# A change to a kernel

A Trainium2 kernel in raw Bass. Each change is traced through the code before it is run; then its result is given, and at the end why.

## The inputs

From the reference program:

~~~python
D_MODEL = 1024
BATCH = 1
SEQ = 256
DEPTH = 2
DEC_BATCH = 1
DEC_SEQ = 32
PAST_LEN = 256
CHUNK = 64
N_EVEN = (DEPTH + 1) // 2
N_ODD = DEPTH // 2
NORM_EPS = 1e-6
CONV_W = 4
DA = 512
NB_A = 8
DBLK_A = DA // NB_A
LRU_C = 8.0
HB = 8
DHB = 64
DB = HB * DHB
N_PREV_CHUNKS = 8
BAND_PAST = N_PREV_CHUNKS * CHUNK
MAX_REL = 128
HC = 8
DK = 128
DV = 128
DCK = HC * DK
DCV = HC * DV
N_QKV = 2 * DCK + DCV
DELTA_CHUNK = 64
N_EXPERTS = 64
TOP_K = 8
N_GROUPS = 8
TOPK_GROUPS = 4
D_EXPERT = 256
D_SHARED = 256
ROUTE_SCALE = 2.5
IN0 = 2 * DA + 3 * DB
IN1 = N_QKV + DCV + 2 * HC
kernel_name = 'hybrid_streaming_encoder_step'
~~~

The reference program's inputs, by name, type and shape:

~~~text
x_prompt: float32 [1, 256, 1024]
x_sample: float32 [1, 32, 1024]
c_prompt: float32 [1, 1024]
c_sample: float32 [1, 1024]
cache_b_k: float32 [1, 1, 256, 8, 64]
cache_b_v: float32 [1, 1, 256, 8, 64]
state_a_conv: float32 [1, 1, 3, 512]
state_a_h: float32 [1, 1, 512]
state_c_conv: float32 [1, 1, 3, 3072]
state_c_S: float32 [1, 1, 8, 128, 128]
norm1_g: float32 [2, 1024]
norm2_g: float32 [2, 1024]
final_g: float32 [1024]
w_mod: float32 [2, 1024, 6144]
b_mod: float32 [2, 6144]
w_in0: float32 [1, 1024, 2560]
w_out0: float32 [1, 1024, 1024]
a_conv_w: float32 [1, 4, 512]
a_conv_b: float32 [1, 512]
a_w_r: float32 [1, 8, 64, 64]
a_b_r: float32 [1, 512]
a_w_i: float32 [1, 8, 64, 64]
a_b_i: float32 [1, 512]
a_lambda: float32 [1, 512]
b_rel_bias: float32 [1, 8, 257]
w_in1: float32 [1, 1024, 4112]
w_out1: float32 [1, 1024, 1024]
c_conv_w: float32 [1, 4, 3072]
c_A_log: float32 [1, 8]
c_dt_bias: float32 [1, 8]
c_norm_g: float32 [1, 128]
router_w: float32 [2, 1024, 64]
router_bias: float32 [2, 64]
e_w_gate: float32 [2, 64, 1024, 256]
e_w_up: float32 [2, 64, 1024, 256]
e_w_down: float32 [2, 64, 256, 1024]
s_w_gate: float32 [2, 1024, 256]
s_w_up: float32 [2, 1024, 256]
s_w_down: float32 [2, 256, 1024]
~~~

## The kernel

This version passes the check below. Parts that the changes do not touch are left out, as marked.

~~~python
import numpy as np
import concourse.bass as bass
from concourse import mybir
F32 = mybir.dt.float32
I32 = mybir.dt.int32
BF16 = mybir.dt.bfloat16
ALU = mybir.AluOpType
ACT = mybir.ActivationFunctionType
AX = mybir.AxisListType
D, NP_, NS, T = 1024, 256, 32, 288
KC = D // 128
GROUPS = [(0, NP_), (NP_, T)]
TILES = [(0, 128), (128, 128), (256, 32)]
CH, EPS = 128, 1e-6
HB, DHB, HC = 8, 64, 8
NE, EG, TOPK, DE = 64, 8, 8, 256
LIM = 4096
BACK = 3000.0
XPAD = NP_ + NS + 6
SEG = NP_ + 3
XW = XPAD - 3
UNIT = 2048
LEVELS = [1, 2, 4, 8, 16, 32, 64]
FIRST_BANKS = [(0, 1, 2, 3, 4, 5), (6, 7, 0, 1, 2, 3)]
LEV_N = [7, 7, 5]
STEP0 = [0, 14, 28]
PROD0 = [0, 12, 24]
MOD_AHEAD = 2
O_BANKS = [1, 4, 6]
STEPS = [(0, 0), (0, 1), (2, 0), (2, 1), (1, 0), (1, 1)]
N_FIXED = 2
KINDS = "SSCDBBDBBDBBBABBDBCBDBDBACBBBC"
ROWS = dict(S=(128,), A=(128,), B=(64, 64), C=(32,) * 4, D=(96, 32))
PLACE0 = dict(A=0, D=2, B=14, C=46, S=NE - N_FIXED)
def rounds():
    at, out = dict(PLACE0), []
    for kind in KINDS:
        out.append((at[kind], ROWS[kind]))
        at[kind] += len(ROWS[kind])
    assert at == dict(A=2, D=14, B=46, C=62, S=NE), at
    return out
def tiles_of(rows):
    w = min(rows)
    return w, [i for i, n in enumerate(rows) for _ in range(n // w)]
ROUNDS = rounds()
NR = len(ROUNDS)
ROUND_OF = {s0 + i: r for r, (s0, rows) in enumerate(ROUNDS) for i in range(len(rows))}
SS_BANK = [7, 7, 2, 7, 2]
ADD_BANKS = [6, 7, 4, 5, 4, 5, 6, 7]
SH_BANKS = [0, 1, 3]
CST_W = dict(ident=128, ones=128, tri=128, mask=7 * 128, before=128, lower=64, iota=T,
             slot=1, eps=2, pick=31, l2=2, fold=2)
SML_W = dict(cond=16, norms=40, bmod=96, aconv=16, aconvb=4, abr=4, abi=4, alam=4, ah0=4, astate=12,
             cconv=96, cstate=72, cnorm=1, alog=8, dtb=8, rb=128, router=1024, wab=128)
def places(widths):
    at, out = 0, {}
    for name, w in widths.items():
        out[name] = (at, at + w)
        at += w
    return out, at
CST, CST_N = places(CST_W)
CST["same"] = CST["ones"]
SML, SML_N = places(SML_W)
MOD_U, IN0_U, OUT0_U, IN1_U, OUT1_U = 24, 10, 4, 16, 4
MOD_B = MOD_U // 2
def moe_units(l):
    out = [("sh", l, 0, n) for n in range(3)]
    def gu(r):
        s0, n = ROUNDS[r][0], len(ROUNDS[r][1])
        return [("gu", l, s0 + i, q) for q in range(2) for i in range(n)]
    def dn(r):
        s0, n = ROUNDS[r][0], len(ROUNDS[r][1])
        return [("dn", l, s0 + i, 0) for i in range(n)]
# ... lines 74 to 79 left out
    return out + dn(NR - 1)
MOD_FIRST = 4
def in0_units():
    out = []
    for n in range(8):
        b = MOD_FIRST + n
        out += [("in", 0, n, 0), ("mod", 0, 2 * b, 0), ("mod", 0, 2 * b + 1, 0)]
    return out + [("in", 0, n, 0) for n in range(8, IN0_U)]
assert MOD_FIRST + 8 == MOD_B
UNITS = ([("mod", 0, n, 0) for n in range(2 * MOD_FIRST)] + in0_units()
         + [("mod", 1, n, 0) for n in range(MOD_U)] + [("out", 0, n, 0) for n in range(OUT0_U)] + moe_units(0)
         + [("in", 1, n, 0) for n in range(IN1_U)] + [("out", 1, n, 0) for n in range(OUT1_U)] + moe_units(1))
NU, NT = 6, 7
def slots_of(units):
    slot, nth, before, newest, loads, held = {}, {}, {}, [-1] * (NU + NT), [0] * (NU + NT), [None] * (NU + NT)
    for i, u in enumerate(units):
        s = min(range(NU + (NT if u[0] in ("sh", "gu", "dn") else 0)), key=lambda s: newest[s])
        newest[s] = i
        loads[s] += 1
        slot[u], nth[u], before[u] = s, loads[s], held[s]
        held[s] = u
    return slot, nth, before
SLOT, NTH, BEFORE = slots_of(UNITS)
SEMS = """ld_small ld_rest ld_att ld_state st_mix st_small st_out w_used mod_row mod_t cond lamn lame lam sq ss rms hs h
 proj_ps proj_ev v_ps v_ev pad conv hst gate_ps gate_e lru_a lru_w ya
 s_ps s_sm p_exp p_nrm pt_ps pt_sb pv_ps pv_sb out_ps out_x
 tm_ps tm_sb h2_st lg_ps zeroed score sct_ps mask picked cnt_ps pick_ps pick_sb perm perm_ps order mask_s
 rank_ps flag gate_parts sel tab_ps ig tab_e onehot
 shu_ps shu_sb shh shd_ps shd_x
 xg0 xg1 trx xta xtb up sg hd trh ht dn ya_e yb_e add_ps add_x
 ab_ps ab_act ab_sb ab_e gcum_ps gcum_e gdec
 padc cc cacc csilu lsq lss lrms qk_n gb_ps gb_e ldif lexp nmat kk_ps tk_ps tk_sb um
 y_ps y_sb z_ps xd u_ps batch ws_ps vn o_ps su_ps s_new o_sb osq oss on
 dve act passed""".split()
OVF = """over_w over_pe over_act over_dve""".split()
ARENA = 29400
TAIL = ARENA - NT * UNIT
def build(nc, t):
    sem = {n: nc.alloc_semaphore(n) for n in SEMS}
    for l in range(2):
        for n in OVF:
            sem[f"{n}{l}"] = nc.alloc_semaphore(f"{n}{l}")
    w_loaded = [nc.alloc_semaphore(f"w_loaded{u}") for u in range(NU + NT)]
    def sb(name, shape, dt=F32):
        return nc.alloc_sbuf_tensor(name, shape, dt)
    ring = sb("ring", [128, NU, UNIT])
    cst = sb("cst", [128, CST_N])
    sml = sb("sml", [128, SML_N])
    x = sb("x", [128, KC, T])
    h = sb("h", [128, KC, T])
    ycat = sb("ycat", [128, KC, T])
    rms = sb("rms", [128, T])
    idle = sb("idle", [128, 1])
    condT = sb("condT", [128, KC, 32])
    mod = sb("mod", [128, 2, 48, 2])
    scale1 = sb("scale1", [128, 2, 2, KC, 2])
    hst = sb("hst", [128, 4, 2])
    cst3 = sb("cst3", [128, 4, 2, 3])
    cc3 = sb("cc3", [128, 24, 2, 3])
# ... lines 139 to 142 left out
    ps = [nc.alloc_psum_tensor(f"ps{b}", [128, 512], F32) for b in range(8)]
    def C(name, p=128):
        return cst[0:p, CST[name][0]:CST[name][1]]
    def M(name, p=128):
        return sml[0:p, SML[name][0]:SML[name][1]]
    def carver(at):
        def carve(*dims):
            n = int(np.prod(dims))
            a = arena[:, at[0]:at[0] + n]
            at[0] += n
            assert at[0] <= ARENA, at[0]
            if len(dims) == 2:
                a = a.rearrange("p (a b) -> p a b", a=dims[0])
            if len(dims) == 3:
                a = a.rearrange("p (a b c) -> p a b c", a=dims[0], b=dims[1])
            return a
        return carve
    ident, ones = C("ident"), C("ones")
    place = [0]
    cv = carver(place)
    xpad, gaT, qT, kT = cv(4, XPAD), cv(4, T), cv(4, T), cv(4, T)
    ksT = cv(4, T)
    vtm, vcache = cv(3, 512), cv(2, 512)
    biasP0, biasP1, biasS = cv(HB, 128), cv(HB, 256), cv(HB, T)
    bdr, bdi = cv(4, 128), cv(4, 128)
    xc, rg, ig_, aa, tt_ = (cv(4, XW) for _ in range(5))
    hh = cv(4, XW)
    lamw = cv(8, 4)
    s_sb, mx, rsum = cv(2, T), cv(2, 2), cv(2, 1)
# ... lines 172 to 191 left out
    def att(t):
        P = TILES[t][1]
        return atm[:, t * 1024:t * 1024 + HC * P].rearrange("p (h i) -> p h i", h=HC)
    def four(buf, P):
        return buf[:, 0:4 * P].rearrange("p (h i) -> p h i", h=4)
# ... lines 197 to 225 left out
        def __init__(self, eng, own):
            self.eng, self.own, self.n = eng, own, {}
        def go(self, ins, name=None):
            name = name or self.own
            self.n[name] = self.n.get(name, 0) + 1
            ins.then_inc(sem[name], 1)
            self.last = name
        def __call__(self, ins, name=None):
            self.go(ins, name)
            self.eng.wait_ge(sem[self.last], self.n[self.last])
    def unit(u):
        s = SLOT[u]
        return ring[:, s, :] if s < NU else tail[:, s - NU, :]
    def wait_unit(eng, u):
        eng.wait_ge(w_loaded[SLOT[u]], 16 * NTH[u])
    with nc.Block() as block:
        @block.sync
        def _(sp):
# ... lines 244 to 258 left out
            def load(u, src):
                if BEFORE[u] is not None:
                    name, v = used(BEFORE[u])
                    sp.wait_ge(sem[name], v)
                if SLOT[u] >= NU and (BEFORE[u] is None or BEFORE[u][1] < u[1]):
                    sp.wait_ge(sem["out_ps"], 8 * u[1] + 1)
                    sp.wait_ge(sem["st_small" if u[1] else "st_mix"], 16 * (5 if u[1] else 4))
                sp.dma_start(unit(u), src).then_inc(w_loaded[SLOT[u]], 16)
            def moe_loads(l):
                W0 = l * (NE + 1) * 3
                expert = {}
                def of_rank(s):
                    return sp.value_load(order[0:1, l, s:s + 1], min_val=0, max_val=NE - 1)
                def weights(e, part):
                    return t["wexp"][bass.ds(e * 3 + (W0 + part), 1), :, :].rearrange("a p n -> p (a n)")
# ... lines 274 to 314 left out
            sp.wait_ge(sem["st_out"], 32)
            sp.wait_ge(sem["st_mix"], 16 * 4)
            sp.wait_ge(sem["st_small"], 16 * 5)
        @block.tensor
        def _(pe):
            mm = nc.tensor.matmul
            tr = nc.tensor.transpose
            def mod_unit(l, n, bank):
                b, q = n // 2, n % 2
                wait_unit(pe, ("mod", l, n, 0))
                for k in range(4):
                    last = mm(ps[bank][32 * k:32 * k + 32, :], condT[:, 4 * q + k, :],
                              unit(("mod", l, n, 0))[:, k * 512:(k + 1) * 512], start=(q == 0), stop=(q == 1),
                              tile_position=(0, 32 * k))
                last.then_inc(sem["w_used"], 1)
            def mod_turn(l, b, bank):
                pe.wait_ge(sem["mod_row"], MOD_B * l + b + 1)
                for q in range(4):
                    last = mm(ps[bank][:, (4 * b + q) * 2:(4 * b + q) * 2 + 2], modrow[:, b % 2, q * 128:(q + 1) * 128],
                              C("fold"), start=True, stop=True)
                last.then_inc(sem["mod_t"], 1)
            def sum_squares(k):
                for c in range(KC):
                    pe.wait_ge(sem["sq"], KC * k + c + 1)
                    last = mm(ps[SS_BANK[k]][:, 0:T], ones, h[:, c, :], start=(c == 0), stop=(c == KC - 1))
                last.then_inc(sem["ss"], 1)
            def halves(k, norm):
                if norm is not None:
                    pe.wait_ge(sem["h"], KC * norm + k + 1)
            def project(stage, l, tiles, base, rhs, rdy, norm=None, between=None, behind=None):
                for i in range(tiles):
# ... lines 346 to 350 left out
                    for k in range(KC):
# ... lines 352 to 354 left out
                        last = mm(ps[i % 4][:, 0:T], unit(n)[:, a * 128:(a + 1) * 128], rhs[:, k, :],
                                  start=(k == 0), stop=(k == KC - 1))
                    last.then_inc(sem["proj_ps" if rdy == "proj_ev" else "out_ps"], 1)
                    if behind is not None:
                        behind(i)
# ... lines 360 to 373 left out
            def mod0(n):
                b = MOD_FIRST + n
                pe.wait_ge(sem["mod_row"], b - 1)
                mod_unit(0, 2 * b, 4 + b % 2)
                mod_unit(0, 2 * b + 1, 4 + b % 2)
                if n:
                    mod_turn(0, b - 1, 7)
            def gate(i):
                g = i - 8
                if g < 0:
                    return
                if g == 0:
                    pe.wait_ge(sem["ld_att"], 16 * 9)
                    pe.wait_ge(sem["conv"], 1)
                else:
                    pe.wait_ge(sem["gate_e"], g)
                mm(ps[6][:, 0:XW], (bdr, bdi)[g // 4][:, g % 4, :], xc[:, g % 4, :], start=True, stop=True)\
                    .then_inc(sem["gate_ps"], 1)
            project("in", 0, 16, 0, h, "proj_ev", 0, mod0, gate)
            mod_turn(0, MOD_B - 1, 7)
            units = [(j, hd) for j in range(3) for hd in range(HB)]
            def scores(n):
                j, hd = units[n]
                t0, P = TILES[j]
                b, c = DHB * (hd % 2), hd // 2
                nk = (128, 256, T)[j]
                keys = ksT if j == 2 else kT
                if n >= 2:
                    pe.wait_ge(sem["s_sm"], n - 1)
                mm(ps[n % 2][0:P, 0:nk], qT[b:b + DHB, c, t0:t0 + P], keys[b:b + DHB, c, 0:nk],
                   start=True, stop=True).then_inc(sem["s_ps"], 1)
            pe.wait_ge(sem["proj_ev"], 16)
            scores(0)
            scores(1)
            pe.wait_ge(sem["gate_e"], 8)
            for kq in range(2):
                wait_unit(pe, ("in", 0, 8 + kq, 0))
                for j, (t0, P) in enumerate(TILES):
                    for k in range(4):
                        last = mm(ps[4 + j][0:P, :], h[:, kq * 4 + k, t0:t0 + P],
                                  unit(("in", 0, 8 + kq, 0))[:, k * 512:(k + 1) * 512],
                                  start=(kq == 0 and k == 0), stop=(kq == 1 and k == 3))
                last.then_inc(sem["v_ps"], 1)
            def mod1(u):
                if u >= 2 and u % 2 == 0:
                    pe.wait_ge(sem["mod_row"], MOD_B + u // 2)
                mod_unit(1, u, 3 if u < MOD_AHEAD else 6)
                if u >= 2 and u % 2 == 0:
                    mod_turn(1, u // 2 - 1, 7)
            for u in range(MOD_AHEAD):
                mod1(u)
            pe.wait_ge(sem["v_ev"], 1)
            for n, (j, hd) in enumerate(units):
                t0, P = TILES[j]
                if n + 2 < len(units):
                    scores(n + 2)
                kts = [(0, 128)] if j == 0 else [(0, 128), (1, 128)] if j == 1 else [(0, 128), (1, 128), (2, 32)]
                pe.wait_ge(sem["p_nrm"], n + 1)
                if n == 1:
                    pe.wait_ge(sem["mod_row"], MOD_B + 1)
                if n >= 2:
                    pe.wait_ge(sem["pt_sb"], n - 1)
                for kt, K in kts:
                    last = tr(ps[2 + n % 2][0:K, kt * 128:kt * 128 + P],
                              s_sb[0:P, n % 2, kt * 128:kt * 128 + K], ident[0:P, 0:P])
                last.then_inc(sem["pt_ps"], 1)
                if n + MOD_AHEAD < MOD_U:
                    mod1(n + MOD_AHEAD)
                pe.wait_ge(sem["pt_sb"], n + 1)
                if n >= 2:
                    pe.wait_ge(sem["pv_sb"], n - 1)
                c = hd // 2
                for kt, K in kts:
                    val = vcache if (j == 2 and kt < 2) else vtm
                    last = mm(ps[4 + n % 2][:, 0:P], val[0:K, kt, c * 128:(c + 1) * 128], pT[0:K, n % 2, kt, 0:P],
                              start=(kt == 0), stop=(kt == kts[-1][0]))
                last.then_inc(sem["pv_ps"], 1)
            mod_turn(1, MOD_B - 1, 7)
            pe.wait_ge(sem["ya"], 1)
            pe.wait_ge(sem["pv_sb"], len(units))
            project("out", 0, 8, 0, ycat, "out_x")
            def moe(l):
                B = NR * l
                for k in range(KC):
                    halves(k, 2 * l + 1)
                    rw = M("router")[:, l * 512 + k * 64:l * 512 + (k + 1) * 64]
                    last = mm(ps[6][0:NE, 0:T], rw, h[:, k, :], start=(k == 0), stop=(k == KC - 1))
                last.then_inc(sem["lg_ps"], 1)
                def to_rows(j):
                    t0, P = TILES[j]
                    for k in range(KC):
                        last = tr(ps[2 * j + k // 4][0:P, (k % 4) * 128:(k % 4 + 1) * 128], h[:, k, t0:t0 + P], ident)
                    last.then_inc(sem["tm_ps"], 1)
# ... lines 467 to 474 left out
                def shared_up(q, m):
                    if q == 0:
                        pe.wait_ge(sem["tm_sb"], 6 * l + m + 1)
                    wait_unit(pe, ("sh", l, 0, q))
                    w = unit(("sh", l, 0, q))
                    for k in range(4):
                        last = mm(ps[m][:, 0:T], w[:, k * 512 + m * 128:k * 512 + (m + 1) * 128], h[:, 4 * q + k, :],
                                  start=(q == 0 and k == 0), stop=(q == 1 and k == 3))
                    if q == 1 or m == 3:
                        last.then_inc(sem["shu_ps"], 1)
                def shared_down(c):
                    if c == 0:
                        pe.wait_ge(sem["shh"], 2 * (l + 1))
                        wait_unit(pe, ("sh", l, 0, 2))
                    if c >= 3:
                        pe.wait_ge(sem["shd_x"], 8 * l + c - 2)
                    w = unit(("sh", l, 0, 2))
                    for a in range(2):
                        last = mm(ps[SH_BANKS[c % 3]][:, 0:T], w[:, a * D + c * 128:a * D + (c + 1) * 128], shT[:, a, :],
                                  start=(a == 0), stop=(a == 1))
                    last.then_inc(sem["shd_ps"], 1)
                def table_of(r, what):
                    b, c = (6, 384 + 16 * r) if r < 3 else (3, 256)
                    s0, n = ROUNDS[r][0], len(ROUNDS[r][1])
                    for j, (t0, P) in enumerate(TILES):
                        if what == "rows":
                            last = mm(ps[b][:, c:c + 2], sel[0:P, r % 4, j, :], ids[0:P, j, :], start=(j == 0), stop=(j == 2))
                        else:
                            last = mm(ps[b][:, c + 2:c + 2 + 3 * n], sel[0:P, r % 4, j, :],
                                      gate3[0:P, j, 3 * s0:3 * (s0 + n)], start=(j == 0), stop=(j == 2))
                    return last
                def take(r):
                    p = r % 2
                    pe.wait_ge(sem[f"xg{p}"], 16 * (NR // 2 * l + r // 2 + 1))
                    if r >= 4:
                        pe.wait_ge(sem["add_x"], KC * (B + r - 4) + 6)
                    for k in range(KC):
                        last = tr(ps[4 + k // 4][:, (k % 4) * 128:(k % 4 + 1) * 128], xgb[:, p, k * 128:(k + 1) * 128], ident)
                    last.then_inc(sem["trx"], 1)
                def tile(w, i):
                    return slice(w * i, w * i + w), ({} if w == 128 else dict(tile_position=(0, w * i)))
                def up(r, q):
                    s0, rows = ROUNDS[r]
                    width, tiles = tiles_of(rows)
                    for i in range(len(rows)):
                        wait_unit(pe, ("gu", l, s0 + i, q))
                    for k in range(4):
                        for p, i in enumerate(tiles):
                            w, at = tile(width, p)
                            last = mm(ps[2][w, :], xgT[:, r % 2, 4 * q + k, w],
                                      unit(("gu", l, s0 + i, q))[:, k * 512:(k + 1) * 512],
                                      start=(q == 0 and k == 0), stop=(q == 1 and k == 3), **at)
                    last.then_inc(sem["up"], 1)
                def hidden(r):
                    pe.wait_ge(sem["hd"], B + r + 1)
                    pe.wait_ge(sem["tab_e"], (NR - 3) * l + min(r + 1, NR - 3))
                    for a in range(2):
                        last = tr(ps[3][:, a * 128:(a + 1) * 128], hid[:, a * 128:(a + 1) * 128], ident)
                    last.then_inc(sem["trh"], 1)
# ... lines 534 to 688 left out
            last.then_inc(sem["gcum_ps"], 1)
            pe.wait_ge(sem["proj_ev"], 48)
            for n in range(16):
                if n % 4 == 0:
# ... lines 693 to 769 left out
            def chunk(n):
                j, g = STEPS[n]
                t0, P = TILES[j]
                ob = ps[O_BANKS[n % 3]][:, 0:4 * P].rearrange("p (h i) -> p h i", h=4)
                return j, t0, P, sst[:, 1 if j == 2 else 0, :, :], ob, range(4 * g, 4 * g + 4)
            def from_state(n):
                j, t0, P, st, ob, hs = chunk(n)
                pe.wait_ge(sem["s_new"], n - 1)
                for a, hd in enumerate(hs):
                    last = mm(ps[3 * (n % 2)][0:P, a * 128:(a + 1) * 128], h[:, hd, t0:t0 + P], st[:, hd, :],
                              start=True, stop=True)
                last.then_inc(sem["ws_ps"], 1)
                if n >= 3:
                    pe.wait_ge(sem["o_sb"], n - 2)
                for a, hd in enumerate(hs):
                    mm(ob[:, a, :], st[:, hd, :], qf[:, hd, t0:t0 + P], start=(a == 0), stop=False)
# ... lines 786 to 804 left out
                pe.wait_ge(sem["on"], max(n - 2, 1))
                mm(ps[n % 4][:, 0:T], ident[0:8, n:n + 1].broadcast_to([8, 128]), lbuf[0:8, 0, 0:T],
                   start=True, stop=True).then_inc(sem["oss"], 1)
            pe.wait_ge(sem["on"], 10)
# ... lines 809 to 813 left out
        def _(act):
            A = nc.scalar.activation
            L = Chain(act, "act")
# ... lines 817 to 819 left out
            act.wait_ge(sem["ld_small"], 16)
            act.wait_ge(sem["pad"], 1)
            L(A(condT[:, :, 0:2], M("cond").rearrange("p (k g) -> p k g", g=2), ACT.Silu), "cond")
            act.wait_ge(sem["lamn"], 1)
            L(A(lamw[:, 1, :], lamw[:, 0, :], ACT.Exp), "lame")
            def warm(func):
                A(idle[:, 0:1], C("eps")[:, 0:1], func)
            def norm_root(k):
                if k:
                    warm(ACT.Sqrt)
                act.wait_ge(sem["ss"], k + 1)
                if k:
                    act.wait_ge(sem["h"], KC * k)
                L(A(rms[:, :], ps[SS_BANK[k]][:, 0:T], ACT.Sqrt, scale=1.0 / D, bias=C("eps")[:, 0:1]), "rms")
            def shift(k, l, which, c):
                act.wait_ge(sem["hs"], KC * k + c + 1)
                (a0, b0), (a1, b1) = GROUPS
                A(h[:, c, a0:b0], h[:, c, a0:b0], ACT.Identity, bias=mod[:, l, 24 * which + c, 0:1])
                A(h[:, c, a1:b1], h[:, c, a1:b1], ACT.Identity, bias=mod[:, l, 24 * which + c, 1:2]).then_inc(sem["h"], 1)
            def mod_rows(l, b, bank):
                act.wait_ge(sem["w_used"], MOD_U * l + 2 * (b + 1))
                if b >= 2:
                    act.wait_ge(sem["mod_t"], MOD_B * l + b - 1)
                A(modrow[:, b % 2, :], ps[bank][:, :], ACT.Copy).then_inc(sem["mod_row"], 1)
            for b in range(MOD_FIRST):
                mod_rows(0, b, b % 2)
# ... lines 846 to 850 left out
            act.dma_start(biasP1, t["biasP1"]).then_inc(sem["ld_att"], 16)
            act.dma_start(biasS[0:NS], t["biasS"]).then_inc(sem["ld_att"], 16)
            act.dma_start(ksT[:, :, 0:NP_], t["kcache"]).then_inc(sem["ld_att"], 16)
            act.dma_start(vcache, t["vcache"]).then_inc(sem["ld_att"], 16)
            act.wait_ge(sem["pad"], 2)
            for hf in range(2):
                for dst, src in ((bdr, t["wr"]), (bdi, t["wi"])):
                    act.dma_start(dst[64 * hf:64 * hf + 64, :, 64 * hf:64 * hf + 64],
                                  src[:, hf, :, :]).then_inc(sem["ld_att"], 16)
            for i in range(16):
                act.wait_ge(sem["proj_ps"], i + 1)
                src, c = ps[i % 4], i % 4
                if i < 4:
                    (A(xpad[:, c, 3:3 + NP_], src[:, 0:NP_], ACT.Copy))
                    A(xpad[:, c, SEG + 3:SEG + 3 + NS], src[:, NP_:T], ACT.Copy).then_inc(sem["proj_ev"], 1)
                elif i < 8:
                    A(gaT[:, c, :], src[:, 0:T], ACT.Copy).then_inc(sem["proj_ev"], 1)
                elif i < 12:
                    A(qT[:, c, :], src[:, 0:T], ACT.Copy).then_inc(sem["proj_ev"], 1)
                else:
                    (A(ksT[:, c, NP_:T], src[:, NP_:T], ACT.Copy))
                    A(kT[:, c, :], src[:, 0:T], ACT.Copy).then_inc(sem["proj_ev"], 1)
                if i >= 8:
                    g = i - 8
                    act.wait_ge(sem["gate_ps"], g + 1)
                    A((rg, ig_)[g // 4][:, g % 4, :], ps[6][:, 0:XW], ACT.Sigmoid,
                      bias=M("abr" if g < 4 else "abi")[:, g % 4:g % 4 + 1]).then_inc(sem["gate_e"], 1)
                if i % 2:
                    mod_rows(0, MOD_FIRST + i // 2, 4 + (MOD_FIRST + i // 2) % 2)
            act.wait_ge(sem["proj_ev"], 16)
            act.dma_start(t["k"], kT).then_inc(sem["st_mix"], 16)
            act.wait_ge(sem["gate_e"], 8)
            act.wait_ge(sem["lam"], 1)
            for c in range(4):
                A(aa[:, c, :], rg[:, c, :], ACT.Exp, scale=lamw[:, 6, c:c + 1])
            for c in range(4):
                ins = A(tt_[:, c, :], rg[:, c, :], ACT.Tanh, scale=lamw[:, 7, c:c + 1])
            ins.then_inc(sem["lru_a"], 1)
            act.wait_ge(sem["lru_w"], 1)
            A(rg[:, :, 0:T], rg[:, :, 0:T], ACT.Tanh, scale=0.7978845608028654).then_inc(sem["lru_a"], 1)
            A(tt_[:, :, :], tt_[:, :, :], ACT.Sqrt).then_inc(sem["lru_a"], 1)
            def softmax_exp(n):
                P, nk = TILES[n // 8][1], (128, 256, T)[n // 8]
                act.wait_ge(sem["s_sm"], n + 1)
                L.go(A(s_sb[0:P, n % 2, 0:nk], s_sb[0:P, n % 2, 0:nk], ACT.Exp, bias=mx[0:P, n % 2, 1:2],
                       accum_out=rsum[0:P, n % 2, :]), "p_exp")
            softmax_exp(0)
            for b in range(MOD_AHEAD // 2):
                mod_rows(1, b, 3)
            act.wait_ge(sem["v_ev"], 1)
            for j, (t0, P) in enumerate(TILES):
                act.dma_start(t["v"][t0:t0 + P, :], vtm[0:P, j, :]).then_inc(sem["st_mix"], 16)
            for n in range(24):
                j, hd = n // 8, n % 8
                t0, P = TILES[j]
                if n + 1 < 24:
                    softmax_exp(n + 1)
                act.wait_ge(sem["pt_ps"], n + 1)
                if n >= 2:
                    act.wait_ge(sem["pv_ps"], n - 1)
                kts = [(0, 128)] if j == 0 else [(0, 128), (1, 128)] if j == 1 else [(0, 128), (1, 128), (2, 32)]
                for kt, K in kts:
                    ins = A(pT[0:K, n % 2, kt, 0:P], ps[2 + n % 2][0:K, kt * 128:kt * 128 + P], ACT.Copy)
                    if kt == kts[-1][0]:
                        ins.then_inc(sem["pt_sb"], 1)
                if n % 2 and n + MOD_AHEAD < MOD_U:
                    mod_rows(1, (n + MOD_AHEAD) // 2, 6)
                act.wait_ge(sem["pv_ps"], n + 1)
                b = DHB * (hd % 2)
                A(ycat[b:b + DHB, 4 + hd // 2, t0:t0 + P], ps[4 + n % 2][b:b + DHB, 0:P], ACT.Copy)\
                    .then_inc(sem["pv_sb"], 1)
            def moe(l):
                B = NR * l
                warm(ACT.Sigmoid)
                act.wait_ge(sem["lg_ps"], l + 1)
                act.wait_ge(sem["st_mix"], 16 * 4)
                if l:
                    act.wait_ge(sem["st_small"], 16 * 5)
                L(A(scoreT[0:NE, 0:T], ps[6][0:NE, 0:T], ACT.Sigmoid), "score")
                for j, (t0, P) in enumerate(TILES):
                    act.wait_ge(sem["tm_ps"], 3 * l + j + 1)
                    for hf in range(2):
                        L(A(rows3[0:P, j, hf * 512:(hf + 1) * 512], ps[2 * j + hf][0:P, :], ACT.Copy), "tm_sb")
                    act.dma_start(H2[t0:t0 + P, :], rows3[0:P, j, :]).then_inc(sem["h2_st"], 16)
                act.wait_ge(sem["pick_ps"], l + 1)
                L(A(pickT[0:NE, :], ps[7][0:NE, 0:T], ACT.Copy), "pick_sb")
                for a in range(2):
                    act.wait_ge(sem["shu_ps"], 5 * l + 2 + 2 * a)
                    A(shs[:, a, :], ps[a][:, 0:T], ACT.Silu)
                    act.wait_ge(sem["shu_ps"], 5 * l + 3 + 2 * a)
                    A(shu_[:, a, :], ps[2 + a][:, 0:T], ACT.Copy).then_inc(sem["shu_sb"], 1)
                def take(r):
                    act.wait_ge(sem["trx"], B + r + 1)
                    if r >= 2:
                        act.wait_ge(sem["up"], 2 * (B + r - 1))
                    A(xgT[:, r % 2, 0:4, :], ps[4][:, :].rearrange("p (k s) -> p k s", k=4), ACT.Copy)\
                        .then_inc(sem["xta"], 1)
                def rows(r):
                    act.wait_ge(sem["dn"], B + r + 1)
                    if r >= 2:
                        act.wait_ge(sem["add_ps"], KC * (B + r - 1))
                    A(yb[:, r % 2, 0:512], ps[0][:, :], ACT.Copy).then_inc(sem["ya_e"], 1)
                take(0)
                for r in range(NR):
# ... lines 955 to 966 left out
                with act.If(more > 0):
                    s = lambda n: sem[f"over_{n}{l}"]
                    act.wait_ge(sem["hd"], B + NR)
                    with act.Fori(0, NE) as e:
                        for j, (t0, P) in enumerate(TILES):
                            act.wait_ge(s("pe"), e * 9 + (3 * j + 1))
                            A(silu_b[0:P], ps[2][0:P, 0:DE], ACT.Silu).then_inc(s("act"), 1)
                            act.wait_ge(s("pe"), e * 9 + (3 * j + 2))
                            A(hidT[:, :, 0:P], ps[3][:, 0:256].rearrange("p (a s) -> p a s", a=2)[:, :, 0:P], ACT.Copy)\
                                .then_inc(s("act"), 1)
                for c in range(KC):
# ... lines 978 to 989 left out
            def conv_silu(n):
                act.wait_ge(sem["cacc"], 4 * (n + 1))
                dst = (qf, kf, vf)[n // 2][:, 4 * (n % 2):4 * (n % 2) + 4, :]
                A(dst[:, :, 0:NP_], cacc[:, n % 2, :, 0:NP_], ACT.Silu)
                A(dst[:, :, NP_:T], cacc[:, n % 2, :, SEG:SEG + NS], ACT.Silu).then_inc(sem["csilu"], 1)
            act.wait_ge(sem["ab_e"], 1)
            L(A(spw[:, 1, :], spw[:, 0, :], ACT.Exp), "ab_act")
# ... lines 997 to 1000 left out
            for i in range(32):
                n, c = i // 4, i % 4
                act.wait_ge(sem["proj_ps"], 16 + i + 1)
                src = ps[i % 4]
                if i < 24:
                    if n >= 2:
                        act.wait_ge(sem["cacc"], 4 * (n - 2) + c + 1)
                    A(raw[:, n % 2, c, 3:3 + NP_], src[:, 0:NP_], ACT.Copy)
                    A(raw[:, n % 2, c, SEG + 3:SEG + 3 + NS], src[:, NP_:T], ACT.Copy).then_inc(sem["proj_ev"], 1)
                else:
                    A(zf[:, i - 24, :], src[:, 0:T], ACT.Silu).then_inc(sem["proj_ev"], 1)
                if c == 3 and 1 <= n <= 6:
                    conv_silu(n - 1)
# ... lines 1014 to 1050 left out
        def _(dve):
            V = nc.vector
            L = Chain(dve, "dve")
            def tt(o, a, b, op):
                return V.tensor_tensor(o, a, b, op)
            def ts(o, a, s1, s2, op0, op1=None):
                return V.tensor_scalar(o, a, s1, s2, op0, op1) if op1 is not None else V.tensor_scalar(o, a, s1, None, op0)
            def stt(o, a, s, b, op0, op1):
                return V.scalar_tensor_tensor(out=o, in0=a, scalar=s, in1=b, op0=op0, op1=op1)
            def log1p(out, e, w1, w2):
                L(ts(w1, e, 2.0, None, ALU.add))
                L(V.reciprocal(w1, w1))
                L(tt(w1, w1, e, ALU.mult))
                L(tt(w2, w1, w1, ALU.mult))
                L(ts(out, w2, 1.0 / 17, None, ALU.mult))
                for k in (15, 13, 11, 9, 7, 5, 3):
                    L(stt(out, out, 1.0 / k, w2, ALU.add, ALU.mult))
                L(stt(out, out, 1.0, w1, ALU.add, ALU.mult))
                L(ts(out, out, 2.0, None, ALU.mult))
# ... lines 1070 to 1074 left out
            L(V.tensor_copy(beforeb[:, :], C("before")))
# ... lines 1076 to 1079 left out
            L(V.memset(xpad[:, :, 0:3], 0.0))
            L(V.tensor_copy(xpad[:, :, SEG:SEG + 3], M("astate").rearrange("p (c j) -> p c j", c=4)))
            lam = M("alam")
            L(ts(lamw[:, 2, :], lam, -1.0, None, ALU.mult))
# ... lines 1084 to 1090 left out
            def square(c):
                L.go(tt(h[:, c, :], x[:, c, :], x[:, c, :], ALU.mult), "sq")
            def vectors(l, bank, turned, m0, m1, norms):
                dve.wait_ge(sem["mod_t"], MOD_B * l + turned)
                L(tt(mod[:, l, m0:m1, :], ps[bank][:, 2 * m0:2 * m1].rearrange("p (m g) -> p m g", g=2),
                     M("bmod")[:, l * 48 + m0:l * 48 + m1].unsqueeze(2).broadcast_to([128, m1 - m0, 2]), ALU.add))
                for w in norms:
                    g_ = M("norms")[:, (2 * l + w) * 8:(2 * l + w + 1) * 8].unsqueeze(2).broadcast_to([128, KC, 2])
                    L(stt(scale1[:, l, w, :, :], mod[:, l, 24 * w + 8:24 * w + 16, :], 1.0, g_, ALU.add, ALU.mult))
            def apply_norm(k, l, which):
                dve.wait_ge(sem["rms"], k + 1)
                L(V.reciprocal(rms[:, :], rms[:, :]))
                if k == 0:
                    vectors(0, 2, MOD_FIRST, 0, 16, (0,))
                for c in range(KC):
                    if l is None:
                        L.go(stt(h[:, c, :], x[:, c, :], M("norms")[:, 32 + c:33 + c], rms[:, :], ALU.mult, ALU.mult), "h")
                        continue
                    for g, (a, b) in enumerate(GROUPS):
                        L.go(stt(h[:, c, a:b], x[:, c, a:b], scale1[:, l, which, c, g:g + 1], rms[:, a:b],
                                 ALU.mult, ALU.mult), "hs" if g else None)
            for c in range(KC):
# ... lines 1113 to 1115 left out
            for c in range(4):
                dve.wait_ge(sem["proj_ev"], c + 1)
                L(ts(xc[:, c, :], xpad[:, c, 0:XW], cw[:, c, 0:1], M("aconvb")[:, c:c + 1], ALU.mult, ALU.add))
                for j in range(1, 4):
                    last = c == 3 and j == 3
                    L(stt(xc[:, c, :], xpad[:, c, j:j + XW], cw[:, c, j:j + 1], xc[:, c, :], ALU.mult, ALU.add),
                      "conv" if last else None)
            L(V.tensor_copy(cst3[:, :, 0, :], xpad[:, :, NP_:NP_ + 3]))
            L(V.tensor_copy(cst3[:, :, 1, :], xpad[:, :, SEG + NS:SEG + NS + 3]))
            dve.wait_ge(sem["proj_ev"], 8)
            L(tt(hh[:, :, 0:T], gaT, gaT, ALU.mult))
            L(ts(hh[:, :, 0:T], hh[:, :, 0:T], 0.044715, 1.0, ALU.mult, ALU.add))
            vectors(0, 7, MOD_B, 16, 48, (1,))
            dve.wait_ge(sem["ld_att"], 16 * 9)
            L(V.memset(biasP0[0:64, :, 64:128], -1e30))
            L(V.memset(biasP1[0:64, :, 192:256], -1e30))
            dve.wait_ge(sem["lru_a"], 1)
            L.go(tt(rg[:, :, 0:T], hh[:, :, 0:T], gaT, ALU.mult))
            L(tt(ig_, ig_, xc, ALU.mult))
            L(tt(xc, aa, aa, ALU.mult))
            L(stt(tt_, xc, 1.0, tt_, ALU.add, ALU.mult), "lru_w")
            dve.wait_ge(sem["lru_a"], 2)
            L(stt(gaT, rg[:, :, 0:T], 1.0, gaT, ALU.add, ALU.mult))
            dve.wait_ge(sem["lru_a"], 3)
            L(tt(tt_, tt_, ig_, ALU.mult))
            for c in range(4):
                L.go(V.tensor_tensor_scan(hh[:, c, 0:NP_], aa[:, c, 0:NP_], tt_[:, c, 0:NP_], 0.0, ALU.mult, ALU.add))
                L(V.tensor_tensor_scan(hh[:, c, SEG:SEG + NS], aa[:, c, SEG:SEG + NS], tt_[:, c, SEG:SEG + NS],
                                       M("ah0")[:, c:c + 1], ALU.mult, ALU.add))
            def softmax_max(n):
                j, hd = n // 8, n % 8
                P, nk = TILES[j][1], (128, 256, T)[j]
                bias = (biasP0, biasP1, biasS)[j]
                dve.wait_ge(sem["s_ps"], n + 1)
                if n >= 2:
                    dve.wait_ge(sem["pt_ps"], n - 1)
                L(stt(s_sb[0:P, n % 2, 0:nk], ps[n % 2][0:P, 0:nk], DHB ** -0.5, bias[0:P, hd, :], ALU.mult, ALU.add))
                L(V.reduce_max(mx[0:P, n % 2, 0:1], s_sb[0:P, n % 2, 0:nk], AX.X))
                L(ts(mx[0:P, n % 2, 1:2], mx[0:P, n % 2, 0:1], -1.0, None, ALU.mult), "s_sm")
            softmax_max(0)
            dve.wait_ge(sem["v_ps"], 2)
            for j, (t0, P) in enumerate(TILES):
                L(V.tensor_copy(vtm[0:P, j, :], ps[4 + j][0:P, :]), "v_ev" if j == 2 else None)
            L(V.tensor_copy(hst[:, :, 0:1], hh[:, :, NP_ - 1:NP_]))
            L(V.tensor_copy(hst[:, :, 1:2], hh[:, :, SEG + NS - 1:SEG + NS]), "hst")
            L(stt(ycat[:, 0:4, 0:NP_], hh[:, :, 0:NP_], 0.5, gaT[:, :, 0:NP_], ALU.mult, ALU.mult))
            L(stt(ycat[:, 0:4, NP_:T], hh[:, :, SEG:SEG + NS], 0.5, gaT[:, :, NP_:T], ALU.mult, ALU.mult), "ya")
            for n in range(24):
                P, nk = TILES[n // 8][1], (128, 256, T)[n // 8]
                if n + 1 < 24:
                    softmax_max(n + 1)
                dve.wait_ge(sem["p_exp"], n + 1)
                L(V.reciprocal(rsum[0:P, n % 2, :], rsum[0:P, n % 2, :]))
                L(ts(s_sb[0:P, n % 2, 0:nk], s_sb[0:P, n % 2, 0:nk], rsum[0:P, n % 2, :], None, ALU.mult), "p_nrm")
            def residual(base, l):
                for i in range(8):
                    dve.wait_ge(sem["out_ps"], base + i + 1)
                    for g, (a, b) in enumerate(GROUPS):
                        (L if g else L.go)(stt(x[:, i, a:b], ps[i % 4][:, a:b], mod[:, l, 16 + i, g:g + 1], x[:, i, a:b],
                                               ALU.mult, ALU.add), "out_x" if g else None)
                    square(i)
            vectors(1, 7, MOD_B, 0, 48, (0, 1))
            residual(0, 0)
            def moe(l):
                B = NR * l
                dve.wait_ge(sem["st_mix"], 16 * 4)
                if l:
                    dve.wait_ge(sem["st_small"], 16 * 5)
                iota = C("iota")
                L.go(ts(slots, iota[:, 0:128], 1.0, None, ALU.add))
                L.go(ts(ids_at, iota, float(-LIM), None, ALU.add))
                L.go(V.reduce_sum(quads, ident.rearrange("p (c i) -> p c i", c=4), AX.X))
                L.go(V.reduce_sum(half, ident.rearrange("p (c i) -> p c i", c=2), AX.X))
                L.go(V.reduce_sum(third[:, 0:1], ident[:, 0:96], AX.X))
                L.go(V.reduce_sum(third[:, 1:2], ident[:, 96:128], AX.X))
                L.go(V.tensor_copy(ranks[0:NE], iota[0:NE, 0:NE]))
                L.go(V.memset(rkb[:, 2, :], 0.0))
                L.go(V.memset(gates[:, 2, :], 1.0))
                L.go(V.memset(capr, 128.0))
# ... lines 1195 to 1234 left out
                L(tt(msk, tmp2, tmp1, ALU.is_lt), "mask")
                L(stt(picked, score, 1e-30, msk, ALU.max, ALU.mult), "picked")
                dve.wait_ge(sem["cnt_ps"], l + 1)
                L.go(stt(keyc[0:NE], ps[6][0:NE, NE:NE + 1], 64.0, tiec[0:NE], ALU.mult, ALU.add))
                L(stt(keyr[0:NE], ps[6][0:NE, 0:NE], 64.0, tier[0:NE], ALU.mult, ALU.add))
                L(ts(keyr[0:NE], keyr[0:NE], keyc[0:NE], None, ALU.is_gt))
                L(V.reduce_sum(rank[0:NE], keyr[0:NE], AX.X))
# ... lines 1242 to 1249 left out
                def sel_of(r):
                    s0, rows = ROUNDS[r]
                    if r >= 4:
                        dve.wait_ge(sem["tab_ps"], (NR + 1) * l + max(r - 2, 4))
                    at = 0
                    for w in sorted(set(rows), reverse=True):
                        n = rows.count(w)
                        ins = tt(sel[:, r % 4, :, at:at + n * w].rearrange("p j (i s) -> p j i s", i=n),
                                 slots[:, 0:w].unsqueeze(1).unsqueeze(1).broadcast_to([128, 3, n, w]),
                                 rkb[:, :, s0:s0 + n].unsqueeze(3).broadcast_to([128, 3, n, w]), ALU.is_equal)
                        at, s0 = at + n * w, s0 + n
                    ins.then_inc(sem["sel"], 1)
                def table(r):
                    c = 384 + 16 * r if r < 3 else 256
                    return ps[6 if r < 3 else 3][:, c:c + 14]
                def rows_of(r):
                    dve.wait_ge(sem["tab_ps"], (NR + 1) * l + ((1, 3, 3)[r] if r < 3 else r + 2))
                    L(V.reduce_sum(rowf[:, r:r + 1], table(r)[:, 0:2], AX.X))
                    L(ts(rowi[:, r:r + 1], rowf[:, r:r + 1], float(LIM), None, ALU.add), "ig")
                def gates_of(r):
                    n = len(ROUNDS[r][1])
                    parts = table(r)[:, 2:2 + 3 * n]
                    dve.wait_ge(sem["tab_ps"], (NR + 1) * l + (4 if r < 3 else r + 2))
                    if n > 1:
                        own_ = quads if n == 4 else half if ROUNDS[r][1] == (64, 64) else third
                        L(tt(gtmp[:, 0:3 * n].rearrange("p (i c) -> p i c", i=n), parts.rearrange("p (i c) -> p i c", i=n),
                             own_.unsqueeze(2).broadcast_to([128, n, 3]), ALU.mult), "tab_e" if r >= 3 else None)
                        parts = gtmp[:, 0:3 * n]
                    L(V.reduce_sum(rowg[:, r:r + 1], parts, AX.X), "tab_e" if r >= 3 and n == 1 else None)
                def onehot_of(r):
                    if r >= 2:
                        dve.wait_ge(sem["add_ps"], KC * (B + r - 1))
                    ts(onehot[:, r % 2, :], ids_at, rowf[:, r:r + 1], rowg[:, r:r + 1], ALU.is_equal, ALU.mult)\
                        .then_inc(sem["onehot"], 1)
# ... lines 1284 to 1305 left out
                def shared_rows(c):
                    dve.wait_ge(sem["shd_ps"], 8 * l + c + 1)
                    for g, (a, b) in enumerate(GROUPS):
                        (L if g else L.go)(stt(x[:, c, a:b], ps[SH_BANKS[c % 3]][:, a:b], mod[:, l, 40 + c, g:g + 1],
                                               x[:, c, a:b], ALU.mult, ALU.add), "shd_x" if g else None)
                def take(r):
                    dve.wait_ge(sem["trx"], B + r + 1)
                    if r >= 2:
                        dve.wait_ge(sem["up"], 2 * (B + r - 1))
                    V.tensor_copy(xgT[:, r % 2, 4:8, :], ps[5][:, :].rearrange("p (k s) -> p k s", k=4))\
                        .then_inc(sem["xtb"], 1)
                def hidden_T(r):
                    dve.wait_ge(sem["trh"], B + r + 1)
                    if r:
                        dve.wait_ge(sem["dn"], B + r)
                    V.tensor_copy(hidT, ps[3][:, 0:256].rearrange("p (a s) -> p a s", a=2)).then_inc(sem["ht"], 1)
                def rows(r):
                    dve.wait_ge(sem["dn"], B + r + 1)
                    if r >= 2:
                        dve.wait_ge(sem["add_ps"], KC * (B + r - 1))
                    V.tensor_copy(yb[:, r % 2, 512:1024], ps[1][:, :]).then_inc(sem["yb_e"], 1)
                def add(r, c):
                    dve.wait_ge(sem["add_ps"], KC * (B + r) + c + 1)
                    for g, (a, b) in enumerate(GROUPS):
                        (L if g else L.go)(stt(x[:, c, a:b], ps[ADD_BANKS[c]][:, a:b], mod[:, l, 40 + c, g:g + 1],
                                               x[:, c, a:b], ALU.mult, ALU.add), "add_x" if g else None)
# ... lines 1332 to 1409 left out
            for n in range(6):
                for c in range(4):
                    i = 4 * n + c
                    r = raw[:, n % 2, c, :]
                    dve.wait_ge(sem["proj_ev"], 16 + i + 1)
                    L(V.tensor_copy(r[:, SEG:SEG + 3], cs1[:, i, :]))
                    L(V.tensor_copy(cc3[:, i, 0, :], r[:, NP_:NP_ + 3]))
# ... lines 1417 to 1486 left out
            for n in range(6):
                j, g = STEPS[n]
                P = TILES[j][1]
# ... lines 1490 to 1511 left out
            dve.wait_ge(sem["on"], 9)
# ... lines 1513 to 1518 left out
        def _(po):
            po.wait_ge(sem["conv"], 1)
            po.wait_ge(sem["hst"], 1)
            po.dma_start(t["aconv"], cst3[:, :, :, :]).then_inc(sem["st_small"], 16)
            po.dma_start(t["ah"], hst[:, :, :]).then_inc(sem["st_small"], 16)
            def gather(index, dst, src, bound):
                return po.indirect_dma_start(dst, None, src, bass.IndirectOffsetOnAxis(ap=index, axis=0),
                                             bounds_check=bound, oob_is_err=False)
            def moe(l):
                B = NR * l
                po.wait_ge(sem["out_ps"], 8 * (l + 1))
                po.wait_ge(sem["st_mix"], 16 * 4)
                if l:
                    po.wait_ge(sem["st_small"], 16 * 5)
                po.memset(scoreT[0:NE, T:384], 1.0).then_inc(sem["zeroed"], 1)
                po.memset(xgb, 0.0).then_inc(sem["zeroed"], 1)
                def fetch(r):
                    if r >= 2:
                        po.wait_ge(sem["trx"], B + r - 1)
                    po.wait_ge(sem["ig"], B + r + 1)
                    po.sem_inc(sem["passed"], 1)
                    gather(rowi[:, r:r + 1], xgb[:, r % 2, :], H2, T - 1).then_inc(sem[f"xg{r % 2}"], 16)
# ... lines 1541 to 1573 left out
    def put(name, v):
        c[:, CST[name][0]:CST[name][1]] = v
# ... lines 1576 to 1591 left out
def kernel(**inputs):
# ... lines 1593 to 1595 left out
    def chunks(v):
        v = v.reshape(v.shape[:-1] + (-1, 128))
        return np.moveaxis(v, -1, 0).reshape(128, -1)
    def tiles(w):
        return np.ascontiguousarray(w.reshape(KC, 128, -1, 2, 128).transpose(2, 1, 3, 0, 4)).reshape(-1, 128, UNIT)
    def halves(w):
        return np.ascontiguousarray(w.reshape(2, 4, 128, 512).transpose(0, 2, 1, 3)).reshape(2, 128, UNIT)
    def expert_units(l):
        gu = np.concatenate([np.concatenate([a["e_w_gate"][l], a["s_w_gate"][l][None]]),
                             np.concatenate([a["e_w_up"][l], a["s_w_up"][l][None]])], axis=-1)
        dn = np.concatenate([a["e_w_down"][l], a["s_w_down"][l][None]])
        out = np.empty((NE + 1, 3, 128, UNIT), np.float32)
        out[:, 0:2] = gu.reshape(NE + 1, 2, 4, 128, 512).transpose(0, 1, 3, 2, 4).reshape(NE + 1, 2, 128, UNIT)
        out[:, 2] = dn.reshape(NE + 1, 2, 128, D).transpose(0, 2, 1, 3).reshape(NE + 1, 128, UNIT)
        return out.reshape(-1, 128, UNIT)
    small = np.zeros((128, SML_N), np.float32)
    def put(name, v):
        small[:, SML[name][0]:SML[name][1]] = v
# ... lines 1614 to 1635 left out
    def band(q0, nq, nk):
        rel = np.clip((q0 + np.arange(nq))[:, None] - np.arange(nk)[None, :], -128, 128) + 128
        return np.ascontiguousarray(table[:, rel].transpose(1, 0, 2))
# ... lines 1639 to 1660 left out
    t = {n: nc.dram_tensor(f"in_{n}", v.shape, F32, kind="ExternalInput").ap() for n, v in arrays.items()}
    t.update({n: nc.dram_tensor(f"out_{n}", s, F32, kind="ExternalOutput").ap() for n, s in outs.items()})
    t["H2"] = nc.dram_tensor("h_rows", (T, D), F32, kind="Internal").ap()
    t["SH"] = nc.dram_tensor("shared_rows", (T, D), F32, kind="Internal").ap()
    t["Y"] = nc.dram_tensor("expert_rows", (T * TOPK, D), F32, kind="Internal").ap()
# ... lines 1666 to 1674 left out
    S = r["S"].transpose(0, 2, 1, 3)
# ... lines 1676 to 1681 left out
~~~

## The check

Each version is built for the chip and then run in the instruction-level simulator with its race detector on. The run must end, and the outputs must be finite and agree with the reference within bounds. A version can fail by a data race, a semaphore race, a deadlock, NaN or inf, wrong values, a read of memory that it has not written, or a refusal by the build. The simulator fills memory that was never written with NaN and refuses most reads of bytes that still belong to an earlier tile.

## Change 1, to the kernel above

~~~diff
--- before.py
+++ after.py
@@ -422,7 +422,6 @@
                     mod_turn(1, u // 2 - 1, 7)
             for u in range(MOD_AHEAD):
                 mod1(u)
-            pe.wait_ge(sem["v_ev"], 1)
             for n, (j, hd) in enumerate(units):
                 t0, P = TILES[j]
                 if n + 2 < len(units):
@@ -437,6 +436,8 @@
                     last = tr(ps[2 + n % 2][0:K, kt * 128:kt * 128 + P],
                               s_sb[0:P, n % 2, kt * 128:kt * 128 + K], ident[0:P, 0:P])
                 last.then_inc(sem["pt_ps"], 1)
+                if n == 0:
+                    pe.wait_ge(sem["v_ev"], 2)
                 if n + MOD_AHEAD < MOD_U:
                     mod1(n + MOD_AHEAD)
                 pe.wait_ge(sem["pt_sb"], n + 1)
@@ -895,16 +896,21 @@
                 L.go(A(s_sb[0:P, n % 2, 0:nk], s_sb[0:P, n % 2, 0:nk], ACT.Exp, bias=mx[0:P, n % 2, 1:2],
                        accum_out=rsum[0:P, n % 2, :]), "p_exp")
             softmax_exp(0)
+            softmax_exp(1)
+            act.wait_ge(sem["v_ps"], 2)
+            A(vtm[:, 0, :], ps[4][:, :], ACT.Copy).then_inc(sem["v_ev"], 1)
             for b in range(MOD_AHEAD // 2):
                 mod_rows(1, b, 3)
-            act.wait_ge(sem["v_ev"], 1)
-            for j, (t0, P) in enumerate(TILES):
-                act.dma_start(t["v"][t0:t0 + P, :], vtm[0:P, j, :]).then_inc(sem["st_mix"], 16)
             for n in range(24):
                 j, hd = n // 8, n % 8
                 t0, P = TILES[j]
-                if n + 1 < 24:
-                    softmax_exp(n + 1)
+                if n:
+                    if n + 1 < 24:
+                        softmax_exp(n + 1)
+                else:
+                    act.wait_ge(sem["v_ev"], 2)
+                    for i, (i0, R) in enumerate(TILES):
+                        act.dma_start(t["v"][i0:i0 + R, :], vtm[0:R, i, :]).then_inc(sem["st_mix"], 16)
                 act.wait_ge(sem["pt_ps"], n + 1)
                 if n >= 2:
                     act.wait_ge(sem["pv_ps"], n - 1)
@@ -1152,21 +1158,28 @@
                 L(stt(s_sb[0:P, n % 2, 0:nk], ps[n % 2][0:P, 0:nk], DHB ** -0.5, bias[0:P, hd, :], ALU.mult, ALU.add))
                 L(V.reduce_max(mx[0:P, n % 2, 0:1], s_sb[0:P, n % 2, 0:nk], AX.X))
                 L(ts(mx[0:P, n % 2, 1:2], mx[0:P, n % 2, 0:1], -1.0, None, ALU.mult), "s_sm")
+            def finish(n):
+                if n == 0:
+                    L(V.tensor_copy(hst[:, :, 0:1], hh[:, :, NP_ - 1:NP_]))
+                    L(V.tensor_copy(hst[:, :, 1:2], hh[:, :, SEG + NS - 1:SEG + NS]), "hst")
+                elif n == 2:
+                    L(stt(ycat[:, 0:4, 0:NP_], hh[:, :, 0:NP_], 0.5, gaT[:, :, 0:NP_], ALU.mult, ALU.mult))
+                elif n == 3:
+                    L(stt(ycat[:, 0:4, NP_:T], hh[:, :, SEG:SEG + NS], 0.5, gaT[:, :, NP_:T], ALU.mult, ALU.mult), "ya")
             softmax_max(0)
-            dve.wait_ge(sem["v_ps"], 2)
-            for j, (t0, P) in enumerate(TILES):
-                L(V.tensor_copy(vtm[0:P, j, :], ps[4 + j][0:P, :]), "v_ev" if j == 2 else None)
-            L(V.tensor_copy(hst[:, :, 0:1], hh[:, :, NP_ - 1:NP_]))
-            L(V.tensor_copy(hst[:, :, 1:2], hh[:, :, SEG + NS - 1:SEG + NS]), "hst")
-            L(stt(ycat[:, 0:4, 0:NP_], hh[:, :, 0:NP_], 0.5, gaT[:, :, 0:NP_], ALU.mult, ALU.mult))
-            L(stt(ycat[:, 0:4, NP_:T], hh[:, :, SEG:SEG + NS], 0.5, gaT[:, :, NP_:T], ALU.mult, ALU.mult), "ya")
+            softmax_max(1)
             for n in range(24):
                 P, nk = TILES[n // 8][1], (128, 256, T)[n // 8]
-                if n + 1 < 24:
+                if 0 < n < 23:
                     softmax_max(n + 1)
                 dve.wait_ge(sem["p_exp"], n + 1)
                 L(V.reciprocal(rsum[0:P, n % 2, :], rsum[0:P, n % 2, :]))
                 L(ts(s_sb[0:P, n % 2, 0:nk], s_sb[0:P, n % 2, 0:nk], rsum[0:P, n % 2, :], None, ALU.mult), "p_nrm")
+                if n == 0:
+                    dve.wait_ge(sem["v_ps"], 2)
+                    L(V.tensor_copy(vtm[:, 1, :], ps[5][:, :]))
+                    L(V.tensor_copy(vtm[0:NS, 2, :], ps[6][0:NS, :]), "v_ev")
+                finish(n)
             def residual(base, l):
                 for i in range(8):
                     dve.wait_ge(sem["out_ps"], base + i + 1)
~~~

### Trace

1. The diff, hunk by hunk.
   - PE: the `v_ev` ≥ 1 wait ahead of the attention loop goes. `v_ev` ≥ 2 now stands inside trip n = 0, after the transposes and before `mod1(2)` (banks 6 and 7).
   - ACT: `softmax_exp(1)` is hoisted. A copy of `ps[4]` to `vtm[:, 0, :]` is added, which increments `v_ev`. The stores of `vtm` move into trip 0, behind `v_ev` ≥ 2.
   - DVE: `softmax_max(1)` is hoisted. The copies of `vtm[1]` and `vtm[2]` (banks 5 and 6) move behind `p_nrm` of trip 0, the last under the name `v_ev`. The `hst` copies move to trip 0 and the two `ycat` writes to trips 2 and 3 (`ya`).

2. PE, trip 0. `scores(2)` waits `s_sm` ≥ 1 and writes bank 0, which DVE read in `softmax_max(0)`. The transpose needs `p_nrm` ≥ 1 and writes bank 2. Bank 2 last held projection tile 14, and `pe.wait_ge(sem["proj_ev"], 16)` precedes. Nothing in that stretch reads `vtm`, so the later wait exposes no early read.

3. Does `mod1(2)` overwrite bank 6 while DVE still copies `ps[6][0:NS, :]`? The DVE increment of `v_ev` rides on that copy, and PE needs the value 2. The two printed producers give one each: ACT from the `vtm[0]` copy, DVE from the `vtm[2]` copy. So 2 requires both, and DVE's bank 5 copy was awaited by its own chain before the bank 6 copy. The first PV product, in bank 4, comes later on PE than the same wait, so ACT's bank 4 read is complete too. Bank 7 in `mod_turn(1, 0, 7)` was last read by `vectors(0, 7, ...)`, earlier in the awaited DVE chain. All four banks are covered.

4. Do ACT and DVE collide in PSUM during the copies? The Trainium skill's PSUM page makes a collision a matter of bank and quadrant. ACT reads bank 4; DVE reads 5 and 6; PE meanwhile writes 3 (`mod1(0)`, `mod1(1)`), then 0 and 2. ACT's bank 3 read in `mod_rows(1, 0, 3)` waits `w_used` ≥ 24 + 2, after both units. Disjoint or ordered.

5. Softmax indices. DVE does maxima 0 and 1 ahead of the loop, none in trip 0, then `0 < n < 23` gives 2 (n = 1) to 23 (n = 22). ACT does exps 0 and 1 ahead, then 2 to 23 in trips 1 to 22. Each index appears once. `softmax_max(1)` uses slot 1 of `s_sb` and `mx` and bank 1, so `s_ps` ≥ 2 suffices. `softmax_max(2)` reuses slot 0 after `pt_ps` ≥ 1. `softmax_exp(2)` rewrites `rsum` slot 0 after `s_sm` ≥ 3, which DVE gives after finishing trip 0. A middle trip, n = 12, does maximum 13 behind `pt_ps` ≥ 12, as needed for slot 1.

6. Is there a cycle? DVE: `s_ps` 1 and 2 (PE, before the value matmuls), `p_exp` 1 (ACT after `s_sm` 1), `v_ps` 2 (PE after `gate_e` 8, which ACT gives before any exp). ACT: `s_sm` 2, `v_ps` 2, `w_used` 26, then `v_ev` 2 from DVE, then `pt_ps` 1. PE: `p_nrm` 1, then `v_ev` 2, then `mod_row` 13, which ACT issued before its `v_ev` wait, then `pt_sb` 1. Each wait has a producer with no dependence back. The unprinted lines of the loader bear only on unit arrival, whose PE consumption order is unchanged. No deadlock appears.

7. `vtm` writers and readers. `vtm[:, 0, :]` by ACT, `[:, 1, :]` and `[0:NS, 2, :]` by DVE cover tiles of 128, 128 and 32 rows. The DMA stores follow `v_ev` ≥ 2, and so does PE's first use. `hst` still precedes the Pool wait on `hst`; `ya` arrives in trip 3, and PE needs it only after the loop. `ycat[:, 0:4]` is disjoint from ACT's chunks 4 to 7. Operands are legal: ScalarE and VectorE may both read PSUM.

8. Now `v_ev` as seen on DVE. `L(V.tensor_copy(vtm[0:NS, 2, :], ps[6][0:NS, :]), "v_ev")` goes through `Chain.__call__`: `go` sets `self.n["v_ev"]` to 1 and increments, then `self.eng.wait_ge(sem[self.last], self.n[self.last])` issues `dve.wait_ge(v_ev, 1)`. Before the change DVE was the only printed incrementer, so 1 meant that its own copy was done. ACT now adds 1 to the same semaphore.

9. Can anything order ACT's increment against that wait? ACT's copy follows `softmax_exp(1)` and `v_ps` ≥ 2. DVE's copy follows `p_exp` ≥ 1 and `v_ps` ≥ 2; `p_exp` 1 comes from exp 0, before ACT's copy. Neither side waits on the other's increment in between. If ACT's copy ends first, `v_ev` is already 1 and DVE's wait passes with its own bank 6 copy still in flight. If DVE is first, its own increment meets it. So the wait at 1 can be met by either of two unordered increments.

10. Does early passage corrupt data? The next DVE instructions are the `hst` copies from `hh`, which touch neither `vtm` nor bank 6. PE and ACT wait for 2. Values would therefore come out right; the fault lies in the semaphore itself, an ambiguous threshold. No other printed wait on `v_ev` uses 1, and the two at 2 are unambiguous.

11. Weighing. Banks, slots, softmax pipeline and progress all close. What remains is the hidden self-wait of the DVE chain on `v_ev` ≥ 1, present on every schedule, with ACT and DVE incrementing the semaphore unordered. A race detector that follows semaphores is expected to refuse it, although the numbers would be unharmed. The forecast is a semaphore race, with some chance that a harmless ambiguity is let through.

Verdict before the run: it fails with a semaphore race (chance of passing: 17 in 100).

### Result

The version failed with a semaphore race.

~~~text
SemaphoreRace: DVE (I-18244) waits for semaphore $122 v_ev >= 1, which can be met by Activation (I-16696) (incremented it to 1) and also by DVE (I-18242) (incremented it to 2): on hardware the wait may pass after either.
~~~

## Why change 1 failed

Another version passed the same check. Against the failing version:

~~~diff
--- before.py
+++ after.py
@@ -101,7 +101,7 @@
     return slot, nth, before
 SLOT, NTH, BEFORE = slots_of(UNITS)
 SEMS = """ld_small ld_rest ld_att ld_state st_mix st_small st_out w_used mod_row mod_t cond lamn lame lam sq ss rms hs h
- proj_ps proj_ev v_ps v_ev pad conv hst gate_ps gate_e lru_a lru_w ya
+ proj_ps proj_ev v_ps v_ev v_ev0 pad conv hst gate_ps gate_e lru_a lru_w ya
  s_ps s_sm p_exp p_nrm pt_ps pt_sb pv_ps pv_sb out_ps out_x
  tm_ps tm_sb h2_st lg_ps zeroed score sct_ps mask picked cnt_ps pick_ps pick_sb perm perm_ps order mask_s
  rank_ps flag gate_parts sel tab_ps ig tab_e onehot
@@ -437,7 +437,8 @@
                               s_sb[0:P, n % 2, kt * 128:kt * 128 + K], ident[0:P, 0:P])
                 last.then_inc(sem["pt_ps"], 1)
                 if n == 0:
-                    pe.wait_ge(sem["v_ev"], 2)
+                    pe.wait_ge(sem["v_ev0"], 1)
+                    pe.wait_ge(sem["v_ev"], 1)
                 if n + MOD_AHEAD < MOD_U:
                     mod1(n + MOD_AHEAD)
                 pe.wait_ge(sem["pt_sb"], n + 1)
@@ -898,7 +899,7 @@
             softmax_exp(0)
             softmax_exp(1)
             act.wait_ge(sem["v_ps"], 2)
-            A(vtm[:, 0, :], ps[4][:, :], ACT.Copy).then_inc(sem["v_ev"], 1)
+            A(vtm[:, 0, :], ps[4][:, :], ACT.Copy).then_inc(sem["v_ev0"], 1)
             for b in range(MOD_AHEAD // 2):
                 mod_rows(1, b, 3)
             for n in range(24):
@@ -908,7 +909,8 @@
                     if n + 1 < 24:
                         softmax_exp(n + 1)
                 else:
-                    act.wait_ge(sem["v_ev"], 2)
+                    act.wait_ge(sem["v_ev0"], 1)
+                    act.wait_ge(sem["v_ev"], 1)
                     for i, (i0, R) in enumerate(TILES):
                         act.dma_start(t["v"][i0:i0 + R, :], vtm[0:R, i, :]).then_inc(sem["st_mix"], 16)
                 act.wait_ge(sem["pt_ps"], n + 1)
~~~

`Chain.__call__` increments a semaphore and then waits on it. `L(V.tensor_copy(vtm[0:NS, 2, :], ps[6][0:NS, :]), "v_ev")` therefore also issues a DVE wait for `v_ev` ≥ 1, since `self.n["v_ev"]` counts only increments made through that chain.

Change 1 lets ACT increment the same semaphore through `A(vtm[:, 0, :], ps[4][:, :], ACT.Copy).then_inc(sem["v_ev"], 1)`. Both copies follow `v_ps` ≥ 2, and no wait orders one increment after the other. In the reported run Activation I-16696 made the value 1 and DVE I-18242 made it 2, so either can meet the wait of I-18244.

The deciding rule lies behind the message: an increment that a wait did not count, but that can also meet it in place of a counted one, must be ordered after the wait or after the increments that the wait counted. In the starting kernel DVE was the only printed incrementer of `v_ev`.

The repair gives ACT its own `v_ev0`, and PE and ACT wait for both semaphores at 1. Each count then has one producer, which is a cure.

On a chip an early pass likely harms nothing (not run). The next DVE instructions copy `hh` into `hst`, touching neither `vtm` nor bank 6, and PE and ACT waited for 2, which needs both copies. The message's statement that the hardware wait may pass after either is true, but no printed reader depends on it.

The trace in hindsight. The forecast was right. Steps 8 and 9 decided it: the hidden self-wait at 1 in `Chain.__call__`, then two increments that nothing orders. The message reports that wait and those two engines, with ACT first to 1 and DVE second to 2. Step 6 noted unprinted loader lines and took unit arrival as unaffected. The result settles the open doubt of step 11, that the checker might let a harmless ambiguity through: it does not. The other changes closed in steps 2 to 7 also stand in the passing version, which supports them for the simulator.

To carry over. When a second engine starts incrementing a semaphore, check every wait on it, including waits hidden in a helper such as `Chain.__call__` whose threshold counts only its own increments.
